# A change to a kernel

A Trainium2 kernel in Tile. Each change is traced through the code before it is run; then its result is given, and at the end why.

## The inputs

From the reference program:

~~~python
D_MODEL = 2048
BATCH = 1
SEQ = 512
DEPTH = 1
CHUNK = 64
N_MIXERS = 2
EPS = 1e-6
SSM_EXPAND = 2
D_INNER = SSM_EXPAND * D_MODEL
SSM_HEADDIM = 64
SSM_HEADS = D_INNER // SSM_HEADDIM
SSM_GROUPS = 8
SSM_HEADS_PER_GROUP = SSM_HEADS // SSM_GROUPS
SSM_STATE = 128
SSM_CONV = 4
SSD_CHUNK = CHUNK
CONV_DIM = D_INNER + 2 * SSM_GROUPS * SSM_STATE
SSM_IN = D_INNER + CONV_DIM + SSM_HEADS
DT_MIN = 1e-3
DT_MAX = 1e-1
POOL_EXPAND = 2
D_POOL = POOL_EXPAND * D_MODEL
POOL_WINDOWS = (2, 4, 8, 16)
POOL_GROUPS = len(POOL_WINDOWS)
POOL_GROUP_DIM = D_POOL // POOL_GROUPS
kernel_name = "hybrid_ssd_multiscale_pool_trunk"
_drawn_inputs = setup_inputs
def setup_inputs(seed: int = 0) -> dict:
    key = jax.random.key(seed)
    ks = jax.random.split(key, 20)
    n_a = (DEPTH + N_MIXERS - 1) // N_MIXERS
    n_b = DEPTH // N_MIXERS
    f32 = jnp.float32
    x = jax.random.normal(ks[0], (BATCH, SEQ, D_MODEL), f32)
    ln_g = 1.0 + 0.05 * jax.random.normal(ks[1], (DEPTH, D_MODEL), f32)
    final_g = 1.0 + 0.05 * jax.random.normal(ks[2], (D_MODEL,), f32)
    ssm_w_in = jax.random.normal(ks[3], (n_a, D_MODEL, SSM_IN), f32) * D_MODEL ** -0.5
    ssm_conv_w = jax.random.normal(ks[4], (n_a, SSM_CONV, CONV_DIM), f32) * SSM_CONV ** -0.5
    ssm_conv_b = 0.01 * jax.random.normal(ks[5], (n_a, CONV_DIM), f32)
    u_dt = jax.random.uniform(ks[6], (n_a, SSM_HEADS), f32)
    dt0 = jnp.exp(u_dt * (np.log(DT_MAX) - np.log(DT_MIN)) + np.log(DT_MIN))
    ssm_dt_bias = dt0 + jnp.log(-jnp.expm1(-dt0))
    ssm_a_log = jnp.log(jax.random.uniform(ks[7], (n_a, SSM_HEADS), f32, 1.0, 16.0))
    ssm_d = 1.0 + 0.1 * jax.random.normal(ks[8], (n_a, SSM_HEADS), f32)
    ssm_norm_g = 1.0 + 0.05 * jax.random.normal(ks[9], (n_a, D_INNER), f32)
    ssm_w_out = jax.random.normal(ks[10], (n_a, D_INNER, D_MODEL), f32) * D_INNER ** -0.5
    pool_w_in = jax.random.normal(ks[11], (n_b, D_MODEL, 2 * D_POOL), f32) * D_MODEL ** -0.5
    pool_w_group = jax.random.normal(ks[12], (n_b, POOL_GROUPS, POOL_GROUP_DIM, POOL_GROUP_DIM), f32) * POOL_GROUP_DIM ** -0.5
    pool_scale = 1.0 + 0.1 * jax.random.normal(ks[13], (n_b, D_POOL), f32)
    pool_w_out = jax.random.normal(ks[14], (n_b, D_POOL, D_MODEL), f32) * D_POOL ** -0.5
    return {"x": x, "ln_g": ln_g, "final_g": final_g,
            "ssm_w_in": ssm_w_in, "ssm_conv_w": ssm_conv_w, "ssm_conv_b": ssm_conv_b,
            "ssm_dt_bias": ssm_dt_bias, "ssm_a_log": ssm_a_log, "ssm_d": ssm_d,
            "ssm_norm_g": ssm_norm_g, "ssm_w_out": ssm_w_out,
            "pool_w_in": pool_w_in, "pool_w_group": pool_w_group,
            "pool_scale": pool_scale, "pool_w_out": pool_w_out}
def setup_inputs(seed=0):
    import zlib
    import numpy as np
    out = dict(_drawn_inputs(seed))
    spreads = {}
    factors = {'ssm_conv_b': 5.767}
    for name, (base, spread) in spreads.items():
        noise = np.random.default_rng([zlib.crc32(name.encode()), seed]).standard_normal(out[name].shape)
        drawn = base * np.exp(spread * noise) if base else spread * noise
        out[name] = __import__('jax').numpy.asarray(drawn.astype(out[name].dtype))
    for name, factor in factors.items():
        out[name] = (out[name] * factor).astype(out[name].dtype)
    return out
~~~

## The kernel

This version passes the check below. Lines that stand in the diff are not repeated here, as marked.

~~~python
from contextlib import ExitStack
import numpy as np
import concourse.bass as bass
import concourse.tile as tile
from concourse import mybir
from concourse._compat import with_exitstack
from concourse.masks import make_identity
F32 = mybir.dt.float32
# ... lines 9 to 15 stand in the diff
KT = DM // P
DI = 4096
G = 8
H = 64
HD = 64
NC = L // P
# ... lines 22 to 27 stand in the diff
    V, S, T, Q = nc.vector, nc.scalar, nc.tensor, nc.gpsimd
    sl = slice(None)
# ... lines 30 to 36 stand in the diff
    ps_mm = ctx.enter_context(psum("ps_mm", 2))
    ph1 = ExitStack()
# ... lines 39 to 48 stand in the diff
    V.memset(one, 1.0)
    S.activation(one, one, AF.Identity)
    par = const.tile([P, 48 * 5 + 2 * NU], F32, name="par")
    convw = par[:, 0:192].rearrange("p (t k) -> p t k", k=4)
    convb = par[:, 192:240]
    dskip = par[:, 240:240 + NU]
# ... lines 55 to 67 stand in the diff
    def rsqrt_small(dst, ssq, pool, n, width, tag, bufs=1):
        v = pool.tile([P, width], F32, name=f"{tag}_v", bufs=bufs)
        V.tensor_scalar(out=v, in0=ssq, scalar1=1.0 / n, scalar2=EPS, op0=ALU.mult, op1=ALU.add)
        r = pool.tile([P, width], F32, name=f"{tag}_r", bufs=bufs)
        S.activation(r, v, AF.Sqrt)
        V.reciprocal(r, r)
        t = pool.tile([P, width], F32, name=f"{tag}_t", bufs=bufs)
        V.tensor_tensor(out=t, in0=r, in1=r, op=ALU.mult)
        V.tensor_tensor(out=t, in0=t, in1=v, op=ALU.mult)
        V.tensor_scalar(out=t, in0=t, scalar1=-0.5, scalar2=1.5, op0=ALU.mult, op1=ALU.add)
        V.tensor_tensor(out=dst, in0=r, in1=t, op=ALU.mult)
# ... lines 79 to 117 stand in the diff
        return raw
# ... lines 119 to 137 stand in the diff
        elif k > 1:
# ... lines 139 to 155 stand in the diff
        V.tensor_tensor(out=lo[:, c, :], in0=raw[:, c, :], in1=hi[:, c, :], op=ALU.subtract)
    q0, q1 = slice(0, 4), slice(4, 8)
    for t in range(2):
        bc_raw(t, 0)
    bc_load(0, 0, q0)
    xraw[0] = load_x(0)
    bc_load(1, 0, q0)
    xraw[1] = load_x(1)
    bc_load(0, 0, q1)
    bc_load(1, 0, q1)
    xraw[2] = load_x(2)
    for k in range(KT):
        if k == 0:
            bc_split(0, 0, q0)
            split_x(0, xraw[0])
            bc_split(1, 0, q0)
        elif k % 2 == 0:
            split_x(k // 2, xraw[k // 2])
        if k % 2 == 0 and k:
            square_x(k // 2 - 1, xraw.pop(k // 2 - 1))
        if k == 2:
            for t in range(2):
                bc_split(t, 0, q1)
            xraw[3] = load_x(3)
        if k == 4:
            for t in range(2):
                bc_raw(t, 1)
                bc_load(t, 1, sl)
                if t == 0:
                    xraw[4] = load_x(4)
            xraw[5] = load_x(5)
        if k == 6:
            for t in range(2):
                bc_split(t, 1, q0)
            xraw[6] = load_x(6)
            xraw[7] = load_x(7)
        if k == 8:
            for t in range(2):
                bc_split(t, 1, q1)
        if k == 10:
            nc.sync.dma_start(par, d["par"])
            get_piece(4)
            nc.sync.dma_start(dab, d["dab"].partition_broadcast(P))
        if k == 12:
            get_piece(5)
# ... lines 201 to 212 stand in the diff
    ones = const.tile([P, P], F32, name="ones")
    Q.memset(ones, 1.0)
    Q.memset(xr[:, 0:3], 0.0)
    rtok = const.tile([P, NC], F32, name="rtok")
    rbc = const.tile([P, L], F32, name="rbc")
    def x_norm():
        pssq = ps_tr.tile([P, L], F32, name="tr")
        for c in range(NC):
            T.matmul(pssq[:, c:c + 1], sx[:, c * P:(c + 1) * P], ones[:, 0:1], start=True, stop=True)
        rsqrt_small(rtok, pssq[:, 0:NC], const, DM, NC, "rx")
        diag = sp.tile([P, NC, P], F32, name="z", bufs=2)
        for c in range(NC):
            V.tensor_scalar(out=diag[:, c, :], in0=ident, scalar1=rtok[:, c:c + 1], scalar2=None, op0=ALU.mult)
        def rest():
            prb = ps_tr.tile([P, L], F32, name="tr")
            for c in range(NC):
                T.matmul(prb[:, c * P:(c + 1) * P], ones, diag[:, c, :], start=True, stop=True)
            V.tensor_copy(out=rbc, in_=prb)
        return rest
    dt = const.tile([P, NC, H], F32, name="dt")
    cs = const.tile([P, NC, H], F32, name="cs")
    nwl = const.tile([P, NC, H], F32, name="nwl")
# ... lines 235 to 242 stand in the diff
            V.tensor_tensor(out=wa[i][:, :, H:P], in0=wd[:, c, :], in1=wa[i][:, :, 0:H], op=ALU.subtract)
        dts["w"] = wa
    def dt_mm():
# ... lines 246 to 253 stand in the diff
    def dt_softplus():
        pt = ps_tr.tile([P, NC, P], F32, name="tr")
        for c in range(NC):
            T.transpose(pt[:, c, :], dts["r"][:, c * P:(c + 1) * P], ident)
        t0 = sp.tile([P, NC, H], F32, name="z", bufs=2)
        t1 = sp.tile([P, NC, H], F32, name="y", bufs=2)
        t2 = sp.tile([P, NC, H], F32, name="z", bufs=2)
        V.tensor_tensor(out=t0, in0=pt[:, :, 0:H], in1=dtb.unsqueeze(1).to_broadcast([P, NC, H]), op=ALU.add)
        V.tensor_tensor(out=t0, in0=pt[:, :, H:P], in1=t0, op=ALU.add)
        V.scalar_tensor_tensor(out=t1, in0=t0, scalar=-1.0, in1=t0, op0=ALU.mult, op1=ALU.max)
        S.activation(t1, t1, AF.Exp, scale=-1.0)
        V.tensor_scalar(out=t2, in0=t1, scalar1=2.0, scalar2=None, op0=ALU.add)
        V.reciprocal(t2, t2)
        V.tensor_tensor(out=t1, in0=t1, in1=t2, op=ALU.mult)
        V.tensor_tensor(out=t2, in0=t1, in1=t1, op=ALU.mult)
        q = sp.tile([P, NC, H], F32, name="y", bufs=2)
        V.tensor_scalar(out=q, in0=t2, scalar1=1.0 / 17, scalar2=None, op0=ALU.mult)
        for n in (15, 13, 11, 9, 7, 5, 3):
            V.scalar_tensor_tensor(out=q, in0=q, scalar=1.0 / n, in1=t2, op0=ALU.add, op1=ALU.mult)
        V.scalar_tensor_tensor(out=q, in0=q, scalar=1.0, in1=t1, op0=ALU.add, op1=ALU.mult)
        V.tensor_scalar(out=t0, in0=t0, scalar1=0.0, scalar2=None, op0=ALU.max)
        V.scalar_tensor_tensor(out=dt, in0=q, scalar=2.0, in1=t0, op0=ALU.mult, op1=ALU.add)
        S.activation(expa, expa, AF.Exp)
        V.scalar_tensor_tensor(out=t1, in0=dt, scalar=-1.0, in1=expa.unsqueeze(1).to_broadcast([P, NC, H]),
                               op0=ALU.mult, op1=ALU.mult)
        dts["a"] = t1
    def dt_sums():
        pc = ps_tr.tile([P, NC, H], F32, name="tr")
        T.matmul(pc, tri, dts["a"], start=True, stop=True)
# ... lines 283 to 306 stand in the diff
            V.scalar_tensor_tensor(out=ca, in0=xr[:, k:k + L], scalar=convw[:, t, k:k + 1], in1=ca,
# ... lines 308 to 348 stand in the diff
            nc.sync.dma_start(ecs[hh * HD:hh * HD + HD, :], escr[2 * u + hh, :].partition_broadcast(HD))
# ... lines 350 to 474 stand in the diff
            V.scalar_tensor_tensor(out=lo[:, j, :], in0=yr[:, j, :], scalar=ng[:, kk:kk + 1],
                                   in1=h[:, j, :].bitcast(F32), op0=ALU.mult, op1=ALU.subtract)
        return h, lo
# ... lines 478 to 492 stand in the diff
    add(b0 + 3, dt_load)
    add(b0 + 10, norm_a)
    add(b0 + 16, norm_b)
    add(b0 + 16, dt_mm)
    add(b0 + 30, g_bt, 0)
    add(b0 + 26, dt_softplus)
# ... lines 499 to 505 stand in the diff
                get_piece(2 * n + k // 8 + 2)
            run(n * KT + k)
            if ps is None:
                ps = ps_mm.tile([P, L], F32, name="mm")
            mm_k(ps, pieces[2 * n + k // 8], k % 8, k)
            if k % 8 == 7:
                del pieces[2 * n + k // 8]
        if n == 2:
# ... lines 514 to 524 stand in the diff
        for k in range(n):
            (hi, lo), (yh, yl) = w[k // 2], ys[blk[k // 2]]
            hi, lo, yh, yl = hi[:, k % 2, :], lo[:, k % 2, :], yh[:, k % 2, tt], yl[:, k % 2, tt]
            T.matmul(ps, yh, hi, start=k == 0, stop=False)
            T.matmul(ps, yh, lo, start=False, stop=False)
            T.matmul(ps, yl, hi, start=False, stop=k == n - 1)
    def y_norm():
        pssq = ps_tr.tile([P, L], F32, name="tr")
        for c in range(NC):
            T.matmul(pssq[:, c:c + 1], sx[:, c * P:(c + 1) * P], ones[:, 0:1], start=True, stop=True)
        rsqrt_small(ry, pssq[:, 0:NC], const, DI, NC, "ry")
    ry = const.tile([P, NC], F32, name="ry")
    ps_o = ps_mm
    add(max(ev) + 8, y_norm)
    wlast = []
    def last_piece(i):
        raw = load_piece(wo_src(blocks[-1][i % 2], i // 2), OSH)
        hi = fp.tile(OSH, F32R, name=f"hi{i}") if i < 7 else op.tile(OSH, F32R, name="hi")
        lo = fp.tile(OSH, F32R, name=f"lo{i}") if i < 7 else op.tile(OSH, F32R, name="lo")
        S.copy(out=hi, in_=raw)
# ... lines 545 to 557 stand in the diff
                    ys[1] = load_y(1)
                if s == 2 and t % 2 == 0 and kb and len(blocks[kb + 1]) > t // 2:
                    p = blocks[kb + 1][t // 2]
                    ys[p] = load_y(p)
                for k in range(2 * nb):
                    run(step)
                    step += 1
                c = slice(s * L, (s + 1) * L)
                a = acc[t][:, c]
                if kb == 2 + t:
                    xt = fp.tile([P, L], F32, name="xt", bufs=3)
# ... lines 569 to 575 stand in the diff
                    V.tensor_tensor(out=a, in0=ps, in1=a, op=ALU.add)
# ... lines 577 to 591 stand in the diff
        xg = acc[t - 1] if t else fp.tile([P, DM], F32, name="xg")
        for s in range(4):
            ps = ps_o.tile([P, L], F32, name="mm")
            mm_o(ps, blocks[-1], wlast[2 * s:2 * s + 2], t)
            a = acc[t][:, s * L:(s + 1) * L]
            V.scalar_tensor_tensor(out=a, in0=ps, scalar=ry[:, t:t + 1], in1=a, op0=ALU.mult, op1=ALU.add)
            sq = fp.tile([P, L], F32, name="sq", bufs=2)
            S.activation(sq, a, AF.Square, accum_out=ss[:, s:s + 1])
            V.tensor_tensor(out=xg[:, s * L:(s + 1) * L], in0=a, in1=fg[:, s * L:(s + 1) * L], op=ALU.mult)
        s1 = fp.tile([P, 1], F32, name="s1", bufs=2)
        V.tensor_reduce(out=s1, in_=ss, axis=mybir.AxisListType.X, op=ALU.add)
        ro = fp.tile([P, 1], F32, name="ro", bufs=2)
        rsqrt_small(ro, s1, fp, DM, 1, "ro", 2)
        n = 2 if t < NC - 1 else 4
        for i in range(n):
            c = slice(i * (DM // n), (i + 1) * (DM // n))
            if i < n - 1:
                V.tensor_scalar(out=xg[:, c], in0=xg[:, c], scalar1=ro, scalar2=None, op0=ALU.mult)
            else:
                S.activation(xg[:, c], xg[:, c], AF.Identity, scale=ro)
            (nc.sync, nc.scalar)[i // (n - 1)].dma_start(out[t * P:(t + 1) * P, c], xg[:, c])
def layout(x, ln_g, final_g, w_in, conv_w, conv_b, dt_bias, a_log, dsk, norm_g, w_out):
    c = np.ascontiguousarray
    w = w_in[0]
    return {
        "x": c(x[0]),
        "xT": c(x[0].T.reshape(KT, P, L).transpose(1, 0, 2)),
        "lng": c(ln_g[0].reshape(KT, P).T),
        "fg": c(final_g),
        "wi": c(w[:, :10240].reshape(KT, P, 80, P).transpose(2, 1, 0, 3)),
        "wdt": c(w[:, 10240:].reshape(KT, P, H).transpose(1, 0, 2)),
        "par": c(np.concatenate([conv_w[0].reshape(4, 48, P).transpose(2, 1, 0).reshape(P, 192),
                                 conv_b[0].reshape(48, P).T, np.repeat(dsk[0], HD).reshape(NU, P).T,
                                 norm_g[0].reshape(NU, P).T], axis=1)),
        "dab": c(np.concatenate([dt_bias[0], a_log[0]])),
        "wo": c(w_out[0].reshape(G, 4, P, 4, L).transpose(0, 3, 2, 1, 4)),
    }
def kernel(x, ln_g, final_g, ssm_w_in, ssm_conv_w, ssm_conv_b, ssm_dt_bias, ssm_a_log, ssm_d,
           ssm_norm_g, ssm_w_out, **unused):
    import concourse.bacc as bacc
# ... lines 632 to 638 stand in the diff
    with tile.TileContext(nc) as tc:
        mamba_layer(tc, d, out)
    r = run_bass_kernel_spmd(nc, [{f"in_{n}": a for n, a in arrays.items()}], core_ids=[0])
    return r.results[0]["out"].reshape(1, L, DM)
~~~

## The check

Each version is built for the chip and then run in the instruction-level simulator with its race detector on. The run must end, and the outputs must be finite and agree with the reference within bounds. A version can fail by a data race, a semaphore race, a deadlock, NaN or inf, wrong values, a read of memory that it has not written, or a refusal by the build. The simulator fills memory that was never written with NaN and refuses most reads of bytes that still belong to an earlier tile. Tile gives a tile its slot at its first write; tiles of one tag take their slots in the order in which the code first writes them, while other ready work may be reordered; a deadlock over slots is found when the kernel is built. The race detector takes semaphore waits and drains, with what follows from them, as order. Queue order serves between TensorE's matmuls and transposes, except in the row-tile case below; on another engine it does not order a compute instruction's write after an earlier compute instruction's read, whatever the distance. It also counts as data races, when nothing orders them, two engines on one PSUM bank and 32-partition quadrant, reads included; two matmuls from different row tiles of one tiling mode into one bank and quadrant; and two Pool instructions in which different Q7 cores both read or both write the same 16 partitions, the cores being counted from each operand's start partition. A wait on an engine's compute instruction covers its earlier compute instructions. Most reads of SBUF or PSUM bytes last written under another tensor's name are refused, padding included.

## Change 1, to the kernel above

~~~diff
--- before.py
+++ after.py
@@ -9,7 +9,7 @@
 F32R = mybir.dt.float32r
 AF = mybir.ActivationFunctionType
 ALU = mybir.AluOpType
-MANUAL = {mybir.EngineType.PE, mybir.EngineType.SP}
+MANUAL = {mybir.EngineType.PE, mybir.EngineType.SP, mybir.EngineType.Pool}
 P = 128
 L = 512
 DM = 2048
@@ -22,6 +22,8 @@
 UPG = 4
 NU = G * UPG
 EPS = 1e-6
+KH = KT // 2
+LH = L // 2
 @with_exitstack
 def mamba_layer(ctx: ExitStack, tc: tile.TileContext, d: dict, out: bass.AP):
     nc = tc.nc
@@ -30,7 +32,6 @@
     ctx.enter_context(tc.manual_schedule(engines=MANUAL))
     const = ctx.enter_context(tc.tile_pool(name="const", bufs=1))
     wp = ctx.enter_context(tc.tile_pool(name="wp", bufs=3))
-    yp0 = ctx.enter_context(tc.tile_pool(name="yp0", bufs=1))
     dram = ctx.enter_context(tc.tile_pool(name="dram", bufs=1, space=bass.MemoryType.DRAM))
     def psum(name, bufs):
         return tc.tile_pool(name=name, bufs=bufs, space=bass.MemoryType.PSUM)
@@ -39,10 +40,10 @@
     sp = ph1.enter_context(tc.tile_pool(name="ssd", bufs=1))
     phx = ExitStack()
     xp = phx.enter_context(tc.tile_pool(name="xhat", bufs=1, side="right"))
+    ps_q = ph1.enter_context(psum("ps_q", 1))
     ps_tr = ph1.enter_context(psum("ps_tr", 2))
     ps_yd = ph1.enter_context(psum("ps_yd", 1))
     ps_yo = ph1.enter_context(psum("ps_yo", 1))
-    ps_st = ph1.enter_context(psum("ps_st", 1))
     lng = const.tile([P, KT], F32, name="lng")
     S.dma_start(lng, d["lng"])
     one = const.tile([P, 1], F32, name="one")
@@ -55,13 +56,13 @@
     ng = par[:, 240 + NU:240 + 2 * NU]
     dab = const.tile([P, 2 * H], F32, name="dab")
     dtb, expa = dab[:, 0:H], dab[:, H:2 * H]
-    def load_piece(src, shape):
-        raw = wp.tile(shape, F32, name="raw", bufs=2)
+    def load_piece(src, shape, name="ra"):
+        raw = wp.tile(shape, F32, name=name, bufs=2 if name == "ra" else 1)
         nc.sync.dma_start(raw, src)
         return raw
-    def split_piece(raw, shape, pool):
-        hi = pool.tile(shape, F32R, name="hi")
-        lo = pool.tile(shape, F32R, name="lo")
+    def split_piece(raw, shape, pool, names=("hi", "lo"), bufs=None):
+        hi = pool.tile(shape, F32R, name=names[0], bufs=bufs)
+        lo = pool.tile(shape, F32R, name=names[1], bufs=bufs)
         S.copy(out=hi, in_=raw)
         V.tensor_tensor(out=lo, in0=raw, in1=hi, op=ALU.subtract)
         return hi, lo
@@ -79,39 +80,45 @@
     yscr = [dram.tile([P, UPG, L], F32, name=f"yscr{g}") for g in range(G)]
     cscr = dram.tile([H, L], F32, name="cscr")
     escr = dram.tile([H, 2 * P], F32, name="escr")
-    seq = [("B", 0), ("C", 0)]
+    NPL = 8
+    seq = [(("B", 0), ("C", 0))]
     for u in range(NU):
         if u % UPG == 2 and u + 2 < NU:
-            seq += [("B", u // UPG + 1), ("C", u // UPG + 1)]
-        seq += [("x", u), ("z", u)]
+            seq.append((("B", u // UPG + 1), ("C", u // UPG + 1)))
+        seq.append((("x", u), ("z", u)))
+    plain = [s for pair in (seq[0], seq[1], seq[2], seq[3]) for s in pair]
+    quads = seq[NPL // 2:]
     tile_of = {"z": 0, "x": 32, "B": 64, "C": 72}
-    at = {s: i for i, s in enumerate(seq)}
+    QS = 28
+    at = {s: i * KT for i, s in enumerate(plain)}
+    for i, pair in enumerate(quads):
+        for s in pair:
+            at[s] = NPL * KT + i * QS
+    END = NPL * KT + len(quads) * QS
     WSH = [P, 8, P]
     OSH = [P, 2, L]
     blocks = [[0], [1]] + [[p, p + 1] for p in range(2, 16, 2)]
     wo_order = [(p, s) for blk in blocks[:-1] for s in range(4) for p in blk]
     def wo_src(p, s):
         return d["wo"][p // 2, s, :, p % 2 * 2:p % 2 * 2 + 2, :]
-    NP = 2 * len(seq)
     pieces = {}
-    def w_src(n):
-        kind, i = seq[n // 2]
-        return d["wi"][tile_of[kind] + i, :, (n % 2) * 8:(n % 2) * 8 + 8, :]
+    opieces = {}
+    rtag = ("ra", "ra", "rb", "rc")
+    def w_half(s, half):
+        kind, i = s
+        return d["wi"][tile_of[kind] + i, :, half * 8:half * 8 + 8, :]
     def get_piece(n):
-        if n in pieces or n >= NP + len(wo_order):
-            return
-        if n < NP:
-            pieces[n] = split_piece(load_piece(w_src(n), WSH), WSH, wp)
-        else:
-            p, s = wo_order[n - NP]
-            pieces[n] = split_piece(load_piece(wo_src(p, s), OSH), OSH, op if n % 4 == 3 else wp)
-    xh = [xp.tile([P, L], F32R, name=f"xh{k}") for k in range(KT)]
-    xl = [xp.tile([P, L], F32R, name=f"xl{k}") for k in range(KT)]
+        if n < 2 * NPL and n not in pieces:
+            pieces[n] = split_piece(load_piece(w_half(plain[n // 2], n % 2), WSH, rtag[n % 4]), WSH, wp)
+    def get_out(n, name="ra"):
+        if n < len(wo_order) and n not in opieces:
+            opieces[n] = split_piece(load_piece(wo_src(*wo_order[n]), OSH, name), OSH, op if n % 4 == 3 else wp)
+    xh = xp.tile([P, KT, L], F32R, name="xh")
+    xl = xp.tile([P, KT, L], F32R, name="xl")
+    SSH = [P, 4, LH]
     xr = sp.tile([P, L + 3], F32, name="xr")
-    xbuf = [("csb", 2), ("csb", 2), ("m", 2), ("msh", 1), ("msl", 1)]
     def load_x(k2):
-        name, bufs = xbuf[k2 % 5]
-        raw = sp.tile([P, 2, L], F32, name=name, bufs=bufs)
+        raw = xp.tile([P, 2, L], F32, name=f"s{k2}")
         n = 2 if k2 else 1
         for j in range(0, 2, n):
             nc.sync.dma_start(raw[:, j:j + n, :], d["xT"][:, 2 * k2 + j:2 * k2 + j + n, :])
@@ -119,19 +126,15 @@
     def split_x(k2, raw):
         for j in range(2):
             k = 2 * k2 + j
-            S.activation(xh[k], raw[:, j, :], AF.Identity, scale=lng[:, k:k + 1])
-            V.scalar_tensor_tensor(out=xl[k], in0=raw[:, j, :], scalar=lng[:, k:k + 1],
-                                   in1=xh[k].bitcast(F32), op0=ALU.mult, op1=ALU.subtract)
+            S.activation(xh[:, k, :], raw[:, j, :], AF.Identity, scale=lng[:, k:k + 1])
+            V.scalar_tensor_tensor(out=xl[:, k, :], in0=raw[:, j, :], scalar=lng[:, k:k + 1],
+                                   in1=xh[:, k, :].bitcast(F32), op0=ALU.mult, op1=ALU.subtract)
     sx = const.tile([P, L], F32, name="sx")
     sqs = []
-    sqbuf = [(n, 2) for n in ("xs", "bc", "y", "z", "csth", "cstl") for _ in range(2)] + \
-        [(n, 1) for n in ("bsl", "bsh")] + [("xd", 2), ("xdth", 2)]
     def square_x(k2, raw):
         for j in range(2):
-            name, bufs = sqbuf[2 * k2 + j]
-            sq = sp.tile([P, L], F32, name=name, bufs=bufs)
-            S.activation(sq, raw[:, j, :], AF.Square)
-            sqs.append(sq)
+            S.activation(raw[:, j, :], raw[:, j, :], AF.Square)
+            sqs.append(raw[:, j, :])
     def add_x(k):
         if k == 0:
             V.tensor_tensor(out=sx, in0=sqs[0], in1=sqs[1], op=ALU.add)
@@ -139,17 +142,17 @@
             V.tensor_tensor(out=sx, in0=sx, in1=sqs[k], op=ALU.add)
     def mm_k(ps, w, k8, k):
         hi, lo = w
-        T.matmul(ps, hi[:, k8, :], xh[k], start=k == 0, stop=False)
-        T.matmul(ps, hi[:, k8, :], xl[k], start=False, stop=False)
-        T.matmul(ps, lo[:, k8, :], xh[k], start=False, stop=k == KT - 1)
-    ps_bc = ps_yd.tile([P, 2, L], F32, name="yd")
+        T.matmul(ps, hi[:, k8, :], xh[:, k, :], start=k == 0, stop=False)
+        T.matmul(ps, hi[:, k8, :], xl[:, k, :], start=False, stop=False)
+        T.matmul(ps, lo[:, k8, :], xh[:, k, :], start=False, stop=k == KT - 1)
+    ps_bc = [ps_q.tile([P, L], F32, name=n) for n in ("S", "R")]
     w0, raws, xraw = {}, {}, {}
     def bc_raw(t, half):
-        raws[t, half] = wp.tile(WSH, F32, name="raw", bufs=2)
-        pool, a, b = (yp0, "yh", "yl") if t and half else (wp, "hi", "lo")
-        w0[t, half] = (pool.tile(WSH, F32R, name=a), pool.tile(WSH, F32R, name=b))
+        raws[t, half] = wp.tile(WSH, F32, name=rtag[2 * half + t], bufs=1 if half else 2)
+        names, bufs = (("h1h", "h1l"), 1) if t and half else (("hi", "lo"), None)
+        w0[t, half] = [wp.tile(WSH, F32R, name=n, bufs=bufs) for n in names]
     def bc_load(t, half, c):
-        nc.sync.dma_start(raws[t, half][:, c, :], w_src(2 * t + half)[:, c, :])
+        nc.sync.dma_start(raws[t, half][:, c, :], w_half(plain[t], half)[:, c, :])
     def bc_split(t, half, c):
         raw, (hi, lo) = raws[t, half], w0[t, half]
         S.copy(out=hi[:, c, :], in_=raw[:, c, :])
@@ -201,12 +204,12 @@
         if k == KT - 1:
             square_x(KT // 2 - 1, xraw.pop(KT // 2 - 1))
         for t in range(2):
-            mm_k(ps_bc[:, t, :], w0[t, k // 8], k % 8, k)
+            mm_k(ps_bc[t], w0[t, k // 8], k % 8, k)
     ident = const.tile([P, P], F32, name="ident")
     make_identity(nc, ident)
     mask = const.tile([P, 3, P], F32, name="mask")
     Q.memset(mask, 1.0)
-    for i in (0, 2):
+    for i in (0, 1):
         Q.affine_select(out=mask[:, i, :], in_=mask[:, i, :], compare_op=ALU.is_ge, fill=0.0, base=0,
                         pattern=[[1, P]], channel_multiplier=-1)
     tri = mask[:, 0, :]
@@ -235,8 +238,8 @@
     win = const.tile([P, 2, H], F32, name="win")
     dts = {}
     def dt_load():
-        wd = load_piece(d["wdt"], [P, KT, HD])
-        wa = [sp.tile([P, KT // 2, P], F32R, name=n) for n in ("msh", "msl")]
+        wd = load_piece(d["wdt"], [P, KT, HD], "rb")
+        wa = [sp.tile([P, KT // 2, P], F32R, name=n) for n in ("csb", "m")]
         for i in range(2):
             c = slice(i * 8, i * 8 + 8)
             S.copy(out=wa[i][:, :, 0:H], in_=wd[:, c, :])
@@ -246,8 +249,8 @@
         ps = ps_tr.tile([P, L], F32, name="tr")
         for k in range(KT):
             w = dts["w"][k // 8][:, k % 8, :]
-            T.matmul(ps, w, xh[k], start=k == 0, stop=False)
-            T.matmul(ps, w, xl[k], start=False, stop=k == KT - 1)
+            T.matmul(ps, w, xh[:, k, :], start=k == 0, stop=False)
+            T.matmul(ps, w, xl[:, k, :], start=False, stop=k == KT - 1)
         dr = sp.tile([P, L], F32, name="y", bufs=2)
         V.tensor_tensor(out=dr, in0=ps, in1=rbc, op=ALU.mult)
         dts["r"] = dr
@@ -283,24 +286,23 @@
         V.tensor_copy(out=cs, in_=pc)
         pl = ps_tr.tile([P, NC, H], F32, name="tr")
         T.matmul(pl, ones, dts["a"], start=True, stop=True)
-        V.tensor_tensor(out=nwl, in0=cs, in1=pl, op=ALU.subtract)
-        V.tensor_tensor(out=win[:, 0, :], in0=nwl[:, 0, :], in1=pl[:, 1, :], op=ALU.subtract)
+        V.tensor_tensor(out=nwl, in0=pl, in1=cs, op=ALU.subtract)
+        V.tensor_tensor(out=win[:, 0, :], in0=nwl[:, 0, :], in1=pl[:, 1, :], op=ALU.add)
         V.tensor_copy(out=win[:, 1, :], in_=nwl[:, 1, :])
-        S.activation(win, win, AF.Exp, scale=-1.0)
+        S.activation(win, win, AF.Exp)
     def dt_spread():
         pct = ps_tr.tile([H, NC, P], F32, name="tr")
         for c in range(NC):
             T.transpose(pct[:, c, :], cs[:, c, :], ident)
-        cst = sp.tile([H, NC, P], F32, name="xd", bufs=2)
+        cst = sp.tile([H, NC, P], F32, name="xd")
         V.tensor_copy(out=cst, in_=pct)
         nc.sync.dma_start(cscr, cst.rearrange("h c l -> h (c l)"))
         ec = sp.tile([H, 2, P], F32, name="y", bufs=2)
         S.activation(ec[:, 0, :], cst[:, 2, :], AF.Exp)
         S.activation(ec[:, 1, :], cst[:, 3, :], AF.Exp, bias=cst[:, 2, P - 1:P])
         nc.sync.dma_start(escr, ec.rearrange("h c l -> h (c l)"))
-    def conv_silu(ps, t, name, bufs):
-        V.tensor_tensor(out=xr[:, 3:L + 3], in0=ps, in1=rbc, op=ALU.mult)
-        ca = sp.tile([P, L], F32, name=name, bufs=bufs)
+    def conv_silu(t, name):
+        ca = sp.tile([P, L], F32, name=name, bufs=2)
         V.tensor_scalar(out=ca, in0=xr[:, 3:L + 3], scalar1=convw[:, t, 3:4], scalar2=convb[:, t:t + 1],
                         op0=ALU.mult, op1=ALU.add)
         for k in range(3):
@@ -308,41 +310,41 @@
                                    op0=ALU.mult, op1=ALU.add)
         S.activation(ca, ca, AF.Silu)
         return ca
+    def normed(ps):
+        V.tensor_tensor(out=xr[:, 3:L + 3], in0=ps, in1=rbc, op=ALU.mult)
     def split(src, shape, name, bufs=1):
         hi = sp.tile(shape, F32R, name=name + "h", bufs=bufs)
         lo = sp.tile(shape, F32R, name=name + "l", bufs=bufs)
         S.copy(out=hi, in_=src)
         V.tensor_tensor(out=lo, in0=src, in1=hi, op=ALU.subtract)
         return hi, lo
-    def mm3(o, a, b, sa, sb):
-        T.matmul(o, a[0][sa], b[0][sb], start=True, stop=False)
-        T.matmul(o, a[0][sa], b[1][sb], start=False, stop=False)
-        T.matmul(o, a[1][sa], b[0][sb], start=False, stop=True)
     gr = [dict() for _ in range(G)]
     un = [dict() for _ in range(NU)]
-    def g_b(g, ps):
-        gr[g]["Bs"] = conv_silu(ps, 32 + g, "bc", 2)
-        gr[g]["B"] = split(gr[g]["Bs"], [P, L], "bs")
+    def g_b(g):
+        gr[g]["B"] = conv_silu(32 + g, "bc")
     def g_bt(g):
         pbt = ps_tr.tile([P, 2, P], F32, name="tr")
         for c in range(2):
-            T.transpose(pbt[:, c, :], gr[g]["Bs"][:, c * P:(c + 1) * P], ident)
-        gr[g]["Bt"] = split(pbt, [P, 2, P], "bt", 2)
-    def g_c(g, ps):
-        gr[g]["C"] = split(conv_silu(ps, 40 + g, "bc", 2), [P, L], "cst", 2)
+            T.transpose(pbt[:, c, :], gr[g]["B"][:, c * P:(c + 1) * P], ident)
+        Bt = sp.tile([P, 2, P], F32, name="bt", bufs=2)
+        S.copy(out=Bt, in_=pbt)
+        gr[g]["Bt"] = Bt
+    def g_c(g):
+        gr[g]["C"] = conv_silu(40 + g, "bc")
+        gr[g]["Cs"] = split(gr[g]["C"][:, LH:L], [P, LH], "cst", 2)
     def g_cb(g):
         cbm = sp.tile([P, 2, 3, P], F32, name="cbm")
+        B, C = gr[g]["B"], gr[g]["C"]
         for i in range(2):
             pcb = ps_tr.tile([P, 3, P], F32, name="tr")
             s0 = slice(i * 2 * P, i * 2 * P + P)
             s1 = slice(i * 2 * P + P, (i + 1) * 2 * P)
-            l2 = slice(i * 2 * P, (i + 1) * 2 * P)
-            mm3(pcb[:, 0:2, :], gr[g]["B"], gr[g]["C"], (sl, s0), (sl, l2))
-            mm3(pcb[:, 2, :], gr[g]["B"], gr[g]["C"], (sl, s1), (sl, s1))
+            T.matmul(pcb[:, 0::2, :], B[:, s0], C[:, i * 2 * P:(i + 1) * 2 * P], start=True, stop=True)
+            T.matmul(pcb[:, 1, :], B[:, s1], C[:, s1], start=True, stop=True)
             V.tensor_tensor(out=cbm[:, i], in0=pcb, in1=mask, op=ALU.mult)
         gr[g]["cbm"] = cbm
     def u_load(u):
-        csb = sp.tile([P, 2, L], F32, name="csb", bufs=2)
+        csb = sp.tile([P, 2, L], F32, name="csb")
         nc.sync.dma_start(csb, cscr[2 * u:2 * u + 2, :].partition_broadcast(P))
         ecs = sp.tile([P, 2 * P], F32, name="ecs", bufs=3)
         for hh in range(2):
@@ -350,125 +352,213 @@
         un[u]["csb"], un[u]["ecs"] = csb, ecs
     def u_decay(u):
         csb, h0, cbm = un[u]["csb"], 2 * u, gr[u // UPG]["cbm"]
-        m = sp.tile([P, 2, 6 * P], F32, name="m", bufs=2)
-        ma = m[:, :, 0:4 * P].rearrange("p c (h l) -> p c h l", h=2)
-        mb = m[:, :, 4 * P:6 * P].rearrange("p c (h l) -> p c h l", h=2)
+        m = sp.tile([P, 2, 6, P], F32, name="m")
         for i in range(2):
             for hh in range(2):
                 h = h0 + hh
                 la = csb[:, hh, i * 2 * P:i * 2 * P + P]
                 lb = csb[:, hh, i * 2 * P + P:(i + 1) * 2 * P]
-                for o, l, b in ((ma[:, i, hh, 0:P], la, cs[:, 2 * i, h:h + 1]),
-                                (ma[:, i, hh, P:2 * P], lb, nwl[:, 2 * i, h:h + 1]),
-                                (mb[:, i, hh, :], lb, cs[:, 2 * i + 1, h:h + 1])):
-                    if i == 0:
-                        S.activation(o, l, AF.Relu, scale=-1.0, bias=b)
-                    else:
-                        V.tensor_scalar(out=o, in0=l, scalar1=b, scalar2=0.0, op0=ALU.subtract, op1=ALU.min)
-        S.activation(m[:, 0, :], m[:, 0, :], AF.Exp, scale=-1.0)
-        S.activation(m[:, 1, :], m[:, 1, :], AF.Exp)
-        for i in range(2):
-            V.tensor_tensor(out=ma[:, i], in0=ma[:, i], op=ALU.mult,
-                            in1=cbm[:, i, 0:2, :].rearrange("p b l -> p (b l)").unsqueeze(1).to_broadcast([P, 2, 2 * P]))
-            V.tensor_tensor(out=mb[:, i], in0=mb[:, i], op=ALU.mult,
-                            in1=cbm[:, i, 2, :].unsqueeze(1).to_broadcast([P, 2, P]))
+                S.activation(m[:, i, hh, :], la, AF.Relu, scale=-1.0, bias=cs[:, 2 * i, h:h + 1])
+                S.activation(m[:, i, 2 + hh, :], lb, AF.Relu, scale=-1.0, bias=cs[:, 2 * i + 1, h:h + 1])
+                S.activation(m[:, i, 4 + hh, :], lb, AF.Exp, bias=nwl[:, 2 * i, h:h + 1])
+        S.activation(m[:, :, 0:4, :], m[:, :, 0:4, :], AF.Exp, scale=-1.0)
+        m6 = m.rearrange("p c (b h) l -> p (c b) h l", h=2)
+        V.tensor_tensor(out=m6, in0=m6, op=ALU.mult,
+                        in1=cbm.rearrange("p c b l -> p (c b) l").unsqueeze(2).to_broadcast([P, 6, 2, P]))
         un[u]["m"] = m
-    def u_x(u, ps):
-        un[u]["xs"] = conv_silu(ps, u, "xs", 2)
+    def u_x(u):
+        un[u]["xs"] = conv_silu(u, "xs")
     def u_xt(u):
         xs, h0 = un[u]["xs"], 2 * u
         pt = ps_tr.tile([P, NC, 2, HD], F32, name="tr")
         for c in range(NC):
             T.transpose(pt[:, c], xs[:, c * P:(c + 1) * P], ident)
-        xd = sp.tile([P, NC, 2, HD], F32, name="xd", bufs=2)
+        xd = sp.tile([P, NC, 2, HD], F32, name="xd")
         V.tensor_tensor(out=xd, in0=pt, in1=dt[:, :, h0:h0 + 2].unsqueeze(3).to_broadcast([P, NC, 2, HD]),
                         op=ALU.mult)
-        if u % 2 == 0:
-            un[u]["xws"] = [sp.tile([P, 2, 2, 2, HD], F32R, name=n) for n in ("xwsh", "xwsl")]
-        hi, lo = [x[:, :, u % 2] for x in un[u - u % 2]["xws"]]
         xw = sp.tile([P, 2, 2, HD], F32, name="xw")
         V.tensor_tensor(out=xw, in0=xd[:, 0:2],
                         in1=win[:, :, h0:h0 + 2].unsqueeze(3).to_broadcast([P, 2, 2, HD]), op=ALU.mult)
-        S.copy(out=hi, in_=xw)
-        V.tensor_tensor(out=lo, in0=xw, in1=hi, op=ALU.subtract)
-        un[u]["xd"] = xd
+        un[u]["xd"], un[u]["xw"] = xd, xw
     def u_state(u):
-        pst = ps_st.tile([P, 4 * HD], F32, name="st")
-        Bt, xw = gr[u // UPG]["Bt"], un[u]["xws"]
-        terms = [(Bt[0], xw[0]), (Bt[0], xw[1]), (Bt[1], xw[0])]
+        pyo = ps_yo.tile([P, 3, P], F32, name="yo")
+        Bt, xw = gr[u // UPG]["Bt"], un[u]["xw"]
         for c in range(2):
-            for i, (a, b) in enumerate(terms):
-                T.matmul(pst, a[:, c, :], b[:, c].rearrange("p u h d -> p (u h d)"), start=c + i == 0, stop=c + i == 3)
-        st = split(pst, [P, 4 * HD], "sts")
-        for i in range(2):
-            un[u + i]["sts"] = [x[:, i * 2 * HD:(i + 1) * 2 * HD] for x in st]
+            T.matmul(pyo[:, 2, :], Bt[:, c, :], xw[:, c].rearrange("p h d -> p (h d)"), start=c == 0, stop=c == 1)
+        un[u]["sts"] = split(pyo[:, 2, :], [P, P], "sts")
+        un[u]["pyo"] = pyo
     def u_yd(u):
         pyd = ps_yd.tile([P, 2, 2 * P], F32, name="yd")
         xs, x, m = un[u]["xs"], un[u]["xd"], un[u]["m"]
         for i in range(2):
             for hh in range(2):
                 r = slice(hh * HD, hh * HD + HD)
-                T.matmul(pyd[r, i, :], x[:, 2 * i, hh, :], m[:, i, hh * 2 * P:(hh + 1) * 2 * P],
+                T.matmul(pyd[r, i, :], x[:, 2 * i, hh, :], m[:, i, hh::4, :],
                          start=i == 0, stop=False, skip_group_check=True)
             for hh in range(2):
                 r = slice(hh * HD, hh * HD + HD)
-                T.matmul(pyd[r, i, P:2 * P], x[:, 2 * i + 1, hh, :], m[:, i, (4 + hh) * P:(5 + hh) * P],
+                T.matmul(pyd[r, i, P:2 * P], x[:, 2 * i + 1, hh, :], m[:, i, 2 + hh, :],
                          start=False, stop=i == 1, skip_group_check=True)
         y = sp.tile([P, L], F32, name="y", bufs=2)
         V.scalar_tensor_tensor(out=y, in0=xs, scalar=dskip[:, u:u + 1], in1=pyd.rearrange("p c l -> p (c l)"),
                                op0=ALU.mult, op1=ALU.add)
         un[u]["y"] = y
-    def u_z(u, ps):
-        z = sp.tile([P, L], F32, name="z", bufs=2)
-        V.tensor_tensor(out=z, in0=ps, in1=rbc, op=ALU.mult)
-        S.activation(z, z, AF.Silu)
-        un[u]["z"] = z
     def u_yo(u):
-        y, ecs = un[u]["y"], un[u]["ecs"]
-        pyo = ps_yo.tile([P, 2 * P], F32, name="yo")
-        mm3(pyo, un[u]["sts"], gr[u // UPG]["C"], (sl,), (sl, slice(2 * P, L)))
+        y, ecs, z = un[u]["y"], un[u]["ecs"], un[u]["z"]
+        pyo = un[u]["pyo"].rearrange("p b l -> p (b l)")[:, 0:2 * P]
+        (ah, al), (bh, bl) = un[u]["sts"], gr[u // UPG]["Cs"]
+        T.matmul(pyo, ah, bh, start=True, stop=False)
+        T.matmul(pyo, ah, bl, start=False, stop=False)
+        T.matmul(pyo, al, bh, start=False, stop=True)
         V.tensor_tensor(out=ecs, in0=pyo, in1=ecs, op=ALU.mult)
         V.tensor_tensor(out=y[:, 2 * P:L], in0=y[:, 2 * P:L], in1=ecs, op=ALU.add)
-        V.tensor_tensor(out=y, in0=y, in1=un[u]["z"], op=ALU.mult)
+        V.tensor_tensor(out=y, in0=y, in1=z, op=ALU.mult)
         nc.sync.dma_start(yscr[u // UPG][:, u % UPG, :], y)
-        sq = un[u]["z"]
         if u == 0:
             S.activation(sx, y, AF.Square)
         else:
-            S.activation(sq, y, AF.Square)
-            V.tensor_tensor(out=sx, in0=sx, in1=sq, op=ALU.add)
+            S.activation(z, y, AF.Square)
+            V.tensor_tensor(out=sx, in0=sx, in1=z, op=ALU.add)
+    lo_, hi_ = slice(0, LH), slice(LH, L)
+    form = {}
+    def x_forms(g, j):
+        k = 4 * g + 2 * j
+        n1, n2 = [(sp if n in ("csb", "m") else wp).tile([P, 2, L], F32, name=n, bufs=1)
+                  for n in (("csb", "m"), ("h1h", "h1l"))[j]]
+        for n, k0 in ((n1, k), (n2, KH + k)):
+            nc.sync.dma_start(n, d["xT"][:, k0:k0 + 2, :])
+            for i in range(2):
+                S.activation(n[:, i, :], n[:, i, :], AF.Identity, scale=lng[:, k0 + i:k0 + i + 1])
+        if j == 0:
+            for f, s in ((1, 0), (2, 4), (4, 8)):
+                form[f, g] = [xp.tile(SSH, F32R, name=f"s{s + 2 * g + i}") for i in range(2)]
+        jj = slice(2 * j, 2 * j + 2)
+        hi = {f: form[f, g][0][:, jj, :] for f in (1, 2, 4)}
+        lo = {f: form[f, g][1][:, jj, :] for f in (1, 2, 4)}
+        t = {f: lo[f].bitcast(F32) for f in lo}
+        V.tensor_tensor(out=t[1], in0=n2[:, :, hi_], in1=n1[:, :, hi_], op=ALU.subtract)
+        V.scalar_tensor_tensor(out=t[2], in0=t[1], scalar=-1.0, in1=n1[:, :, lo_], op0=ALU.mult, op1=ALU.subtract)
+        V.scalar_tensor_tensor(out=t[4], in0=t[2], scalar=-1.0, in1=n2[:, :, lo_], op0=ALU.mult, op1=ALU.subtract)
+        for f in lo:
+            S.copy(out=hi[f], in_=t[f])
+            V.tensor_tensor(out=lo[f], in0=t[f], in1=hi[f], op=ALU.subtract)
+    def x_form3(j):
+        kk = slice(2 * j, 2 * j + 2)
+        h, lo = xh[:, kk, hi_], xl[:, kk, hi_]
+        hf, lf = h.bitcast(F32), lo.bitcast(F32)
+        V.tensor_tensor(out=hf, in0=xh[:, kk, lo_], in1=h, op=ALU.subtract)
+        V.tensor_tensor(out=lf, in0=xl[:, kk, lo_], in1=lo, op=ALU.subtract)
+        V.tensor_tensor(out=lf, in0=hf, in1=lf, op=ALU.add)
+        S.copy(out=h, in_=lf)
+        V.tensor_tensor(out=lo, in0=lf, in1=h, op=ALU.subtract)
+    def q_split(n, f, own=False):
+        raw = qs[n][f]
+        qs[n, f] = split_piece(raw, WSH, wp, *((("h1h", "h1l"), 1) if own else ()))
+    def q_load(n, f, half, tile_, name):
+        qs.setdefault(n, {})[f] = load_piece(w_half(quads[n][tile_], half), WSH, name)
+    def q_add(n, f, old, half, tile_):
+        raw = qs[n][old]
+        nc.gpsimd.dma_start(raw, w_half(quads[n][tile_], half), accum_op=ALU.add)
+        qs[n][f] = raw
+    qs = {}
+    def q_events(n):
+        b = NPL * KT + n * QS
+        for o, f, a in ((-34, q_load, ("R11", 0, 0, "ra")), (-15, q_split, ("R11", True)),
+                        (-15, q_add, ("T1", "R11", 0, 1)), (-2, q_split, ("T1",)),
+                        (-2, q_add, ("T2", "T1", 1, 1)), (13, q_split, ("T2",)),
+                        (13, q_add, ("T4", "T2", 1, 0)), (24, q_split, ("T4",)),
+                        (-7, q_load, ("R12", 0, 1, "rb")), (-6, q_add, ("T3", "R12", 1, 1)),
+                        (21, q_split, ("T3",)),
+                        (-10, q_load, ("R21", 1, 0, "rc")), (1, q_split, ("R21",)),
+                        (2, q_load, ("R22", 1, 1, "rc")), (17, q_split, ("R22",))):
+            add(b + o, f, n, *a)
+    def operand(f, k):
+        if f in (1, 2, 4):
+            return [x[:, k % 4, :] for x in form[f, k // 4]]
+        k0, tt = {11: (0, lo_), 3: (0, hi_), 12: (KH, lo_), 22: (KH, hi_)}[f]
+        return [x[:, k0 + k, tt] for x in (xh, xl)]
+    def product(ps, w, f, first, step):
+        for k in range(KH):
+            if k % 2 == 0:
+                run(step + k // 2)
+            hi, lo = w()
+            ah, al = operand(f, k)
+            T.matmul(ps, hi[:, k, :], ah, start=first and k == 0, stop=False, skip_group_check=True)
+            T.matmul(ps, hi[:, k, :], al, start=False, stop=False, skip_group_check=True)
+            T.matmul(ps, lo[:, k, :], ah, start=False, stop=k == KH - 1, skip_group_check=True)
+    def pair(n, prev):
+        b = NPL * KT + n * QS
+        (kp, ip), (kq, iq) = quads[n]
+        half = slice((n % 2) * LH, (n % 2) * LH + LH)
+        A = ps_mm.tile([P, L], F32, name="mm")
+        s_, r_ = [ps_q.tile([P, L], F32, name=x)[:, half] for x in ("S", "R")]
+        sn = sp.tile([P, 2, LH], F32, name="sn")
+        zq = xr[:, 3:L + 3] if kq == "C" else sp.tile([P, L], F32, name="z", bufs=2)
+        W = lambda f: lambda: qs[n, f]
+        product(s_, W("R11"), 11, True, b)
+        S.copy(out=A[:, lo_], in_=s_)
+        if prev:
+            prev(b + 4)
+        product(r_, W("T1"), 1, True, b + 8)
+        S.copy(out=sn[:, 1, :], in_=r_)
+        product(A[:, lo_], W("R21"), 12, False, b + 12)
+        product(s_, W("T2"), 2, False, b + 16)
+        S.copy(out=sn[:, 0, :], in_=s_)
+        product(r_, W("R22"), 4, False, b + 20)
+        V.tensor_tensor(out=zq[:, lo_], in0=r_, in1=sn[:, 0, :], op=ALU.add)
+        product(s_, W("T3"), 3, False, b + 24)
+        V.tensor_tensor(out=zq[:, hi_], in0=s_, in1=sn[:, 1, :], op=ALU.add)
+        S.copy(out=A[:, hi_], in_=s_)
+        if kq == "C":
+            V.scalar_tensor_tensor(out=zq, in0=zq, scalar=-1.0, in1=rbc, op0=ALU.mult, op1=ALU.mult)
+            g_c(iq)
+        else:
+            V.tensor_tensor(out=zq, in0=zq, in1=rbc, op=ALU.mult)
+            S.activation(zq, zq, AF.Silu, scale=-1.0)
+            un[iq]["z"] = zq
+        def last(step):
+            product(A[:, hi_], W("T4"), 22, False, step)
+            normed(A)
+            (g_b if kp == "B" else u_x)(ip)
+            qs.pop(n)
+        return last
     ev = {}
     def add(step, f, *a):
         ev.setdefault(step, []).append((f, a))
     for g in range(1, G):
-        b = at["B", g] * KT
-        add(b + (27 if g > 1 else 31), g_bt, g)
-        add(b + (76 if g > 1 else 80), g_cb, g)
-    usual = [-14, 10, 31, 40, 41, 39, 44, 47]
-    ramp = [[57, 62, 54, 83, 84], [28, 56, 48, 84, 85, 73, 88, 92], [-10, 22, 33, 44, 45],
-            [-6, 14, 31, 40, 41, 39, 44, 47]]
+        b = at["B", g] + (0 if ("B", g) in plain else 20)
+        add(b + 30, g_bt, g)
+        add(b + 80, g_cb, g)
+    ramp = [[57, 62, 54, 73, 84, 90], [48, 57, 48, 66, 82, 88]]
     for u in range(NU):
-        b = at["x", u] * KT
-        w = ramp[u] if u < len(ramp) else usual
-        for o, f in zip((*w[:3], w[4]), (u_load, u_decay, u_xt, u_yd)):
-            add(b + o, f, u)
-        if u % 2:
-            add(b + w[5], u_state, u - 1)
-            add(b + w[6], u_yo, u - 1)
-            add(b + w[7], u_yo, u)
+        w = ramp[u] if u < len(ramp) else [24, 38, 50, 58, 61, 66]
+        for o, f in zip(w, (u_load, u_decay, u_xt, u_state, u_yd, u_yo)):
+            add(at["x", u] + o, f, u)
+    for n in range(len(quads)):
+        q_events(n)
+    for i in range(4):
+        add(49 + 7 * i, x_forms, i // 2, i % 2)
+        add(120 + 2 * i, x_form3, i)
     def run(step):
         for f, a in ev.pop(step, ()):
             f(*a)
     def finish(n, ps):
-        kind, i = seq[n]
-        {"B": g_b, "C": g_c, "x": u_x, "z": u_z}[kind](i, ps)
+        kind, i = plain[n]
+        if kind == "z":
+            z = sp.tile([P, L], F32, name="z", bufs=2)
+            V.tensor_tensor(out=z, in0=ps, in1=rbc, op=ALU.mult)
+            S.activation(z, z, AF.Silu)
+            un[i]["z"] = z
+        else:
+            normed(ps)
+            {"B": g_b, "C": g_c, "x": u_x}[kind](i)
     def load_y(p):
-        pool = yp0 if p % 4 == 0 else fp if p % 4 == 3 else op
-        yr = (yp0 if p == 0 else op).tile([P, 2, L], F32, name="yr", bufs=1)
+        pool = wp if p % 4 == 0 else fp if p % 4 == 3 else op
+        yr = (wp if p == 0 else op).tile([P, 2, L], F32, name="ra" if p == 0 else "yr", bufs=1 + (p == 0))
         nc.sync.dma_start(yr, yscr[p // 2][:, p % 2 * 2:p % 2 * 2 + 2, :])
         bufs = 2 if p % 4 in (1, 2) else 1
-        h = pool.tile([P, 2, L], F32R, name="yh", bufs=bufs)
-        lo = pool.tile([P, 2, L], F32R, name="yl", bufs=bufs)
+        h = pool.tile([P, 2, L], F32R, name="h1h" if p % 4 == 0 else "yh", bufs=bufs)
+        lo = pool.tile([P, 2, L], F32R, name="h1l" if p % 4 == 0 else "yl", bufs=bufs)
         for j in range(2):
             kk = 2 * p + j
             S.activation(h[:, j, :], yr[:, j, :], AF.Identity, scale=ng[:, kk:kk + 1])
@@ -478,15 +568,17 @@
     ys = {}
     def first_y():
         ys[0] = load_y(0)
-    add(len(seq) * KT - 56, first_y)
+    add(END - QS + 8, first_y)
+    add(END - 9, get_out, 0, "rc")
+    add(END - 4, get_out, 1, "rb")
     b0 = 2 * KT
     st = {}
     def norm_a():
         st["rest"] = x_norm()
     def norm_b():
         st["rest"]()
-        finish(0, ps_bc[:, 0, :])
-        finish(1, ps_bc[:, 1, :])
+        finish(0, ps_bc[0])
+        finish(1, ps_bc[1])
         finish(2, st["x0"])
     for k in range(KT):
         add(b0 + k // 2, add_x, k)
@@ -499,7 +591,7 @@
     add(b0 + 37, g_cb, 0)
     add(b0 + 53, dt_sums)
     add(b0 + 56, dt_spread)
-    for n in range(2, len(seq)):
+    for n in range(2, NPL):
         ps = None
         for k in range(KT):
             if k % 8 == 0:
@@ -514,11 +606,14 @@
             st["x0"] = ps
         else:
             finish(n, ps)
+    prev = None
+    for n in range(len(quads)):
+        prev = pair(n, prev)
+    prev(END)
     phx.close()
-    assert NP + 3 not in pieces
     op = ctx.enter_context(tc.tile_pool(name="op", bufs=1, side="right"))
     acc = [op.tile([P, DM], F32, name=f"acc{t}") for t in range(NC)]
-    step = len(seq) * KT
+    step = END + 4
     def mm_o(ps, blk, w, t):
         tt = slice(t * P, (t + 1) * P)
         n = 2 * len(blk)
@@ -545,13 +640,13 @@
         V.tensor_tensor(out=lo, in0=raw, in1=hi, op=ALU.subtract)
         wlast.append((hi, lo))
     fp = None
-    n0 = NP
+    n0 = 0
     for kb, blk in enumerate(blocks[:-1]):
         nb = len(blk)
         for s in range(4):
             for t in range(NC):
                 if t % 2 == 0 and (nb == 2 or t == 0):
-                    get_piece(n0 + 2 + t // 2)
+                    get_out(n0 + 2 + t // 2)
                 if kb > 3 and s % 2 and t == 1 and len(wlast) < 7:
                     last_piece(len(wlast))
                 if kb == 0 and s == 0 and t == 1:
@@ -569,7 +664,7 @@
                     nc.sync.dma_start(xt, d["x"][t * P:(t + 1) * P, c])
                     V.scalar_tensor_tensor(out=a, in0=a, scalar=ry[:, t:t + 1], in1=xt, op0=ALU.mult, op1=ALU.add)
                 ps = ps_o.tile([P, L], F32, name="mm")
-                mm_o(ps, blk, [pieces[n0 + i] for i in range(nb)], t)
+                mm_o(ps, blk, [opieces[n0 + i] for i in range(nb)], t)
                 if kb == 0:
                     S.copy(out=a, in_=ps)
                 elif kb <= t + 1:
@@ -577,15 +672,15 @@
                 else:
                     V.scalar_tensor_tensor(out=a, in0=ps, scalar=ry[:, t:t + 1], in1=a, op0=ALU.mult, op1=ALU.add)
             for i in range(nb):
-                del pieces[n0 + i]
+                del opieces[n0 + i]
             n0 += nb
-        if kb == 0:
-            assert not ev
-            ph1.close()
-            ps_o = ctx.enter_context(psum("ps_o", 6))
-            fp = ctx.enter_context(tc.tile_pool(name="fp", bufs=1))
-            fg = fp.tile([P, DM], F32, name="fg")
-            nc.sync.dma_start(fg, d["fg"].partition_broadcast(P))
+            if kb == 1 and s == 1:
+                assert not ev
+                ph1.close()
+                ps_o = ctx.enter_context(psum("ps_o", 6))
+                fp = ctx.enter_context(tc.tile_pool(name="fp", bufs=1))
+                fg = fp.tile([P, DM], F32, name="fg")
+                nc.sync.dma_start(fg, d["fg"].partition_broadcast(P))
     last_piece(7)
     for t in range(NC):
         ss = fp.tile([P, 4], F32, name="ss", bufs=2)
@@ -632,7 +727,7 @@
     from concourse.bass_utils import run_bass_kernel_spmd
     arrays = layout(*[np.asarray(a) for a in (x, ln_g, final_g, ssm_w_in, ssm_conv_w, ssm_conv_b,
                                               ssm_dt_bias, ssm_a_log, ssm_d, ssm_norm_g, ssm_w_out)])
-    nc = bacc.Bacc("TRN2", target_bir_lowering=False, num_devices=1)
+    nc = bacc.Bacc("TRN2", target_bir_lowering=False, num_devices=1, dynamic_dma_scratch_size=1024)
     d = {n: nc.dram_tensor(f"in_{n}", a.shape, mybir.dt.from_np(a.dtype), kind="ExternalInput").ap()
          for n, a in arrays.items()}
     out = nc.dram_tensor("out", (L, DM), F32, kind="ExternalOutput").ap()
~~~

### Trace

1. Diff in order.
 - `MANUAL` gains Pool; `KH`=8 and `LH`=256 are added.
 - Pool `yp0` goes; PSUM `ps_q` (tags S, R) replaces `ps_st`.
 - Raw tags become ra (2), rb, rc; `split_piece` takes names, adding h1h/h1l.
 - `seq` becomes pairs: 8 plain tiles, then 36 `quads` of `QS`=28 steps.
 - `xh`/`xl` become single tiles; x is staged and squared in tags s0..s7.
 - Mask order changes; `dt_load` moves to csb/m; the sign of `nwl`/`win` flips.
 - `g_cb` and `u_state` use fp32 operands; `m` and `csb` drop to one buffer; the state shares the `yo` tile.
 - `x_forms`, `x_form3`, `q_*`, `product` and `pair` are new, with accumulating Pool DMAs.
 - The event table has new offsets; the output phase uses `opieces`; the DMA scratch is 1024.

2. Algebra of `pair`. Weights: a=(tile 0, half 0), b=(0,1), c=(1,0), d=(1,1). x: p, q are the low/high tokens of K half 0; r, s those of half 1. `q_add` gives T1=a+c, T2=a+c+d, T4=a+b+c+d, T3=c+d. `x_forms` gives s-q, q-s-p, p+s-q-r; `x_form3` gives p-q. Low of A: ap, then +br. `zq` low: (a+c)(s-q)+d(p+s-q-r)+ap+(a+c+d)(q-s-p) = -cp-dr. `zq` high: -cq-ds. High of A: aq-as-cs-ds+(a+b+c+d)s = aq+bs. The negative sign is undone by `scale=-1.0` and by `scalar=-1.0` for C. The values agree.

3. Does `product(A[:, lo_], W("R21"), 12, False, ...)` add to the value that `S.copy(out=A[:, lo_], in_=s_)` wrote? The Trainium skill (PSUM) says that ScalarE writes leave the written bits alone and a matmul without the start flag adds only where the bit is set. Plain tiles n=2..7 put full 512-column groups into both `mm` slots, so every bit is set, and pairs never start in A. It adds. For S and R, one start opens each tile's half and the rest accumulate; the new tile waits for the old tag's release.

4. PSUM banks: mm 2 + S, R 2 + tr 2 + yd 1 + yo 1 = 8. That fits.

5. SBUF bytes per partition while xp is open. wp: ra 8192, rb and rc 8192, hi/lo 24576, h1 8192 = 49152. xp: xh, xl 65536 and s0..s11 49152 = 114688 (the third form uses s8..s11). sp: xr about 2064, csb 4096, m 6144, xs/bc/y/z 16384, cbm 3072, bt 2048, cst 4096, ecs 3072, xd 2048, xw 1024, sts 1024, sn 2048 = 47120. const about 12320. The sum is about 223280, against 229376 less a 1024 scratch = 228352. It fits, taking the scratch argument as bytes per partition.

6. Does `x_form3` overwrite xh while plain C1 still reads it? C1 runs steps 112..127. Form j runs at 120+2j on chunks 2j and 2j+1, consumed at steps 112+2j and 113+2j. The last, j=3 at 126, touches chunks 6 and 7, used by 119. Code order is right, and Tile orders the overwrite after the reads.

7. Tags s0..s7 hold squares until `add_x`, whose last step is 32+7=39; `x_forms` starts at 49. csb and m hold dt weights until `dt_mm` at 48. No overlap.

8. Event steps for the single-buffer tiles. `plain` is B0,C0,x0,z0,x1,z1,B1,C1, so at[B,1]=96. Quads: x2 at 128, x3 at 156, x4 at 184. Offsets for u≥2 are load 24, decay 38, xt 50, state 58, yd 61, yo 66. So u=2: load 152, decay 166, xt 178, state 186, yd 189. u=3: load 180, decay 194, xt 206. `add(b + 80, g_cb, g)` with b=96, since `("B", 1)` is in `plain`, puts `g_cb(1)` at 176.

9. Question: `cbm` has one buffer (`sp.tile([P, 2, 3, P], F32, name="cbm")`, pool bufs=1). Has group 0 finished with it at 176? `u_decay(3)` takes `gr[u // UPG]["cbm"]` with 3//4=0, so it reads group 0's tile at 194, after `g_cb(1)` at 176 first writes the new one. The first write of the new cbm must therefore wait for the multiply of `u_decay(3)`. VectorE and ScalarE are not in `MANUAL`, so that work could be scheduled ahead, provided its own inputs and slots can come.

10. What `u_decay(3)` needs: its csb, and the slot of `m`, now single (`sp.tile([P, 2, 6, P], F32, name="m")`). The previous `m` belongs to u=2 and is read by the matmuls of `u_yd(2)` at 189. PE is in `MANUAL`, so these stay in code order behind everything at 176..188.

11. PE between them: `g_cb(1)` at 176 fills two `pcb` tiles of tag tr, where `ps_tr` has 2 buffers. Each is read only by `V.tensor_tensor(out=cbm[:, i], in0=pcb, ...)`, which waits for the cbm slot. Next is `u_xt(2)` at 178: `pt = ps_tr.tile(...)`, written by PE transposes. Both tr slots are held by the two pcb tiles, so these transposes cannot start and PE stops. Both steps run within the R22 product of pair 1 (176..179), in that order.

12. The cycle: transposes of `u_xt(2)` → a tr slot → the cbm(1) write → release of cbm(0) → `u_decay(3)` → the `m` slot → `u_yd(2)` on PE → behind `u_xt(2)`, whose `xd` it also reads. No freedom on VectorE or ScalarE breaks it: every link is a slot, a data dependence or the manual PE order.

13. Are later groups the same? g=2: at[B,2]=128+4*28=240, plus 20, so `g_cb(2)` is at 340; x7 is quad 6 at 296, decay 334, before 340. Later groups keep that distance. The old code had x3 at 160 with ramp offset 14, decay 174, before 176. Only group 1 crosses.

14. Pool DMAs accumulating into raw: each follows the split of the former sum (-15, -15; -2, -2; 13, 13), and Tile orders the write after those reads. No race shows there.

15. Ranking: algebra, bits, banks and space close. The slot cycle around step 176 does not depend on timing and should be met when the build allocates slots. The forecast is a deadlock.

Verdict before the run: it deadlocks (chance of passing: 5 in 100).

### Result

The version deadlocked.

~~~text
DeadlockException: Deadlock detected!
Tile xd_822 (needed by I-823, InstTensorCopy from kernel.py::298) is waiting for a slot of tag 'xd' (without tag= or offset=, a tile's tag is its name) of pool 'ssd' (bufs=1); all of that tag's slots are held by xd_801.
If the tiles on a line above must be live at the same time, raise bufs= for their tag or give some of them another tag.
  line 734, in kernel: with tile.TileContext(nc) as tc:
~~~

## Why change 1 failed

Another version passed the same check. Against the failing version (the hunks that bear on the fault; 5 others are left out):

~~~diff
--- before.py
+++ after.py
@@ -294,7 +294,7 @@
         pct = ps_tr.tile([H, NC, P], F32, name="tr")
         for c in range(NC):
             T.transpose(pct[:, c, :], cs[:, c, :], ident)
-        cst = sp.tile([H, NC, P], F32, name="xd")
+        cst = sp.tile([H, NC, P], F32, name="y", bufs=2)
         V.tensor_copy(out=cst, in_=pct)
         nc.sync.dma_start(cscr, cst.rearrange("h c l -> h (c l)"))
         ec = sp.tile([H, 2, P], F32, name="y", bufs=2)
@@ -526,9 +528,8 @@
     def add(step, f, *a):
         ev.setdefault(step, []).append((f, a))
     for g in range(1, G):
-        b = at["B", g] + (0 if ("B", g) in plain else 20)
-        add(b + 30, g_bt, g)
-        add(b + 80, g_cb, g)
+        add(at["B", g] + (30 if ("B", g) in plain else 50), g_bt, g)
+        add(at["x", 4 * g] + 24, g_cb, g)
     ramp = [[57, 62, 54, 73, 84, 90], [48, 57, 48, 66, 82, 88]]
     for u in range(NU):
         w = ramp[u] if u < len(ramp) else [24, 38, 50, 58, 61, 66]
~~~

The message names tag `xd` of pool `ssd`, with one slot. Change 1 dropped `bufs=2` from both users: `xd = sp.tile([P, NC, 2, HD], F32, name="xd")` in `u_xt` and `cst = sp.tile([H, NC, P], F32, name="xd")` in `dt_spread`.

With at[x,0]=32, ramp offset 54 puts `u_xt(0)` at step 86. `dt_spread` runs at 32+56=88. So xd_801 is `u_xt(0)`'s tile, and xd_822 is `cst`, first written by `V.tensor_copy(out=cst, in_=pct)`.

The holder's last readers are the matmuls of `u_yd(0)`, at 32+84=116. They need `m` from `u_decay(0)` (94), which needs `csb` from `u_load(0)` (89). That load reads `cscr`, which is filled by the DMA from `cst`. So `cst` waits for a release that needs `cst`. Data dependences alone close the cycle.

Before the change these steps were also 86 and 88; the second `xd` slot protected them. The repair's `cst = sp.tile([H, NC, P], F32, name="y", bufs=2)` takes `cst` off the tag and cures the cycle. The deciding rule, that a tile waits while its tag's slots are all held, comes from the message.

On a chip. The build stops while the instructions are being ordered, so no program exists and nothing reaches a chip.

The trace in hindsight. The outcome came by a wrong cause. Steps 9 to 12 decided it, with a cycle over `cbm` near step 176; the reported one is over `xd` at step 88.

Step 8 lists event steps only for u≥2, so 86 and 88 for `xd` were never compared. Step 15, "the slot cycle around step 176 ... should be met when the build allocates slots", is false: the reported stop is `cst` at step 88. Step 14's "each follows the split of the former sum" is false for one of the four accumulating DMAs: T3's, at -6, follows only the load of `R12` at -7.

The `cbm` cycle recounts correctly: `g_cb(1)` 96+80=176, `u_xt(2)` 178, `u_yd(2)` 189, `u_decay(3)` 194. It is a likely second fault, not run. The passing version lacks it: `add(at["x", 4 * g] + 24, g_cb, g)` gives 184+24=208, after 194. The result leaves the algebra step unsettled for the failing version.

To carry over. When a change cuts a tag to one slot, list every tile under that name, the start-up ones included, and check that the earlier tile's last reader does not depend on data passed through the later tile, DRAM round trips counted.
